# A change to a kernel

A Trainium2 kernel in raw Bass. Each change is traced through the code before it is run; then its result is given, and at the end why.

## The inputs

From the reference program:

~~~python
D_MODEL = 1024
BATCH = 1
SEQ = 256
DEPTH = 1
GRID_W = 64
ATTN_HEADS = 8
HEAD_DIM = 64
ATTN_WIDTH = ATTN_HEADS * HEAD_DIM
WIN_ROWS = 8
WIN_COLS = 16
Q_COLS = 16
BAND_COLS = 2 * WIN_COLS
CONV_WIDTH = D_MODEL - ATTN_WIDTH
CONV_K = 31
IN_WIDTH = 3 * ATTN_WIDTH + 2 * CONV_WIDTH
N_EXPERTS = 16
EC_CAPACITY_FACTOR = 2
EXPERT_FF = 2048
NORM_EPS = 1e-6
CTX_LEN = 256
N_ADA = 6
DIFF_HEADS = 8
DIFF_DH = 64
Q_W = 2 * DIFF_HEADS * DIFF_DH
K_W = 2 * DIFF_HEADS * DIFF_DH
V_W = DIFF_HEADS * 2 * DIFF_DH
ATTN_OUT = V_W
Q_BLK = 128
ROPE_BASE = 10000.0
SGU_CHUNK = 128
SGU_GROUPS = 8
SGU_W = 1024
SGU_GROUP_W = SGU_W // SGU_GROUPS
Z_W = 2 * SGU_W
GATE_W = 2 * D_MODEL
IN_W = Q_W + K_W + V_W + Z_W + GATE_W
PEER_HEADS = 8
PEER_N_KEYS = 128
PEER_N_EXPERTS = PEER_N_KEYS * PEER_N_KEYS
PEER_TOPK = 16
PEER_PK_DIM = 128
PEER_Q_DIM = 2 * PEER_PK_DIM
PEER_BLK = 128
RMS_EPS = 1e-6
_drawn_inputs = setup_inputs
def setup_inputs(seed=0):
    out = dict(first_inputs(seed))
    for name, value in second_inputs(seed + 1).items():
        if name != "x":
            out[name + "_2"] = value
    return out
def setup_inputs(seed=0):
    import zlib
    import numpy as np
    out = dict(_drawn_inputs(seed))
    spreads = {}
    factors = {'rpb': 3.313,
     'conv_ln_g': 3.01,
     'conv_ln_b': 3.164,
     'attn_out_g': 3.298,
     'conv_out_g': 3.202,
     'norm2_g': 4.326,
     'g_pre_mix_2': 6.353,
     'g_post_mix_2': 7.188,
     'g_pre_ffn_2': 2.728,
     'g_post_ffn_2': 8.0,
     'b_gate_2': 8.0,
     'lambda_q1_2': 4.053,
     'lambda_k1_2': 2.784,
     'lambda_q2_2': 8.0,
     'lambda_k2_2': 8.0,
     'subln_g_2': 8.0,
     'sgu_ln_g_2': 8.0,
     'sgu_ln_b_2': 8.0,
     'sgu_b_2': 8.0}
    for name, (base, spread) in spreads.items():
        noise = np.random.default_rng([zlib.crc32(name.encode()), seed]).standard_normal(out[name].shape)
        drawn = base * np.exp(spread * noise) if base else spread * noise
        out[name] = __import__('jax').numpy.asarray(drawn.astype(out[name].dtype))
    for name, factor in factors.items():
        out[name] = (out[name] * factor).astype(out[name].dtype)
    return out
~~~

## The kernel

This version passes the check below. Parts that the changes do not touch are left out, as marked.

~~~python
import concourse.bass as bass
import concourse.mybir as mybir
import numpy as np
F32 = mybir.dt.float32
U32 = mybir.dt.uint32
ALU = mybir.AluOpType
ACT = mybir.ActivationFunctionType
AX = mybir.AxisListType.X
MULT, ADD, SUB, MAX, EQ = ALU.mult, ALU.add, ALU.subtract, ALU.max, ALU.is_equal
NS = 6
SLOT = 4096
NARENA = 25904
PACK = [
# ... lines 14 to 36 left out
    def hit(self, owner, kind, *key, also=(), by=1):
        assert self.owner.setdefault(kind, owner) == owner, kind
        self.n[kind] = self.n.get(kind, 0) + by
        for name in ((kind, *key), *also):
            if self.dry:
                assert name not in self.value, name
                self.value[name] = kind, self.n[kind]
            else:
                assert self.value[name] == (kind, self.n[kind]), name
        return self.sem(kind), by
# ... lines 47 to 49 left out
    def wait_ge(self, *event):
        if event and not self.ev.dry:
            kind, n = self.ev.value[event]
            if self.seen.get(kind, 0) < n:
                self.eng.wait_ge(self.ev.sem(kind), n)
                self.seen[kind] = n
    def hit(self, *event, also=(), by=1):
        return self.ev.hit(self.own, *event, also=also, by=by)
    def step(self, ins):
        self.n += 1
        ins.then_inc(self.ev.sem(self.own), 1)
    def wait_step(self):
        if self.seen.get(self.own, 0) < self.n:
            self.eng.wait_ge(self.ev.sem(self.own), self.n)
            self.seen[self.own] = self.n
# ... lines 65 to 75 left out
        self.ids, self.n, self.last = list(range(8)), 0, {}
    def use(self, *group, at=None):
        b = at
        if at is None:
            b = self.ids[self.n % len(self.ids)]
            self.n += 1
        before = self.last.get(b, ())
        self.last[b] = group
        self.of[group] = b
        return b, before
    def at(self, *group):
        return self.of.get(group, 0)
def build(nc, D, out):
    from contextlib import ExitStack
    ctx = ExitStack()
    with ctx:
        PK = ctx.enter_context(nc.sbuf_tensor("PK", [128, NPACK], F32))
        AR = ctx.enter_context(nc.sbuf_tensor("AR", [128, NARENA + NS * SLOT], F32))
        PS = ctx.enter_context(nc.psum_tensor("PS", [128, 8, 512], F32))
        ev = Events(lambda name: ctx.enter_context(nc.semaphore(name)))
        banks = Banks()
        def pk(name):
            o, n = OFF[name]
            return PK[:, o:o + n]
        def ar(off, *shape):
            n = 1
            for s in shape:
                n *= s
            t = AR[:, off:off + n]
            if len(shape) == 2:
                return t.rearrange("p (a b) -> p a b", a=shape[0])
            if len(shape) == 3:
                return t.rearrange("p (a b c) -> p a b c", a=shape[0], b=shape[1])
            return t
        ident, ones = pk("ident"), pk("ones")
# ... lines 111 to 116 left out
        X, XN, HT, MOD, SM = ar(0, 2, 1024), ar(2048, 2, 1024), ar(4096, 8, 256), ar(6144, 48, 2), ar(6240, 208)
        W0 = 6448
        taken = [0]
        def small(n):
            taken[0] += n
            assert taken[0] <= 208
            return SM[:, taken[0] - n:taken[0]]
        ss1, ssc, ssa, ss2, lm, ss3, ss4 = small(2), small(2), small(2), small(2), small(4), small(2), small(2)
        COL = small(64).rearrange("p (q j) -> p q j", q=8)
# ... lines 126 to 131 stand in the diff
        o += 3072 + 1144
        DW, SQ, S1, PT = ar(o, 4, 256), ar(o + 1024, 4, 256), ar(o + 2048, 4, 2, 256), ar(o + 4096, 2, 2, 256)
        AT, MT = ar(o + 5120, 2, 512), ar(o + 6144, 8, 256)
        MR, SCP = ar(NARENA - 1280, 1024), ar(NARENA - 256, 8, 32)
        TMPR, MX, LS, BIAS = ar(o + 9472, 256), ar(o + 9728, 32), ar(o + 9760, 16), ar(o + 9776, 8, 512)
        JQ = S1[:, :, :, :].rearrange("p r a k -> p r (a k)")
        KCT, VC = ar(W0, 8, 256), ar(W0 + 2048, 2, 1024)
        o = W0 + 4096
        LATER, OH = ar(o, 8, 384), ar(o + 4096, 2, 512)
        FIRST = ar(NARENA - 1280, 8, 128)
# ... lines 142 to 150 stand in the diff
        LG, AFT, TV, TI, TF = ar(o, 2, 16), ar(o + 32, 2, 256), ar(o + 544, 32), ar(o + 576, 32).bitcast(U32), ar(o + 608, 32)
        CR, BD, REP, msk = ar(o + 640, 512), ar(SPARE + 4096, 16, 32), ar(o + 1152, 2, 4, 32), ar(o + 1472, 2)
        HCT, CX = ar(o + 1536, 8, 256), ar(o + 3584, 2, 1024)
# ... lines 154 to 159 left out
        YB, BG, BU, BH, BE = [0, 1, 2, 3], 4, 5, 6, 7
        BB = BU
# ... lines 162 to 167 left out
        DM, PAIRSUM, OYT = pk("wr").rearrange("p (x d) -> p x d", x=16), pk("wr"), HT
# ... lines 169 to 177 left out
        same32, fold, PART = pk("same32"), cw[:, 0:64].rearrange("p (m t) -> p m t", m=2), ar(o + 10240, 4, 512)
        BV, EI = ar(o + 6144, 16, 16), ar(o + 6400, 16, 16).bitcast(U32)
        DOT, WT, GT, SMX = ar(o + 6656, 16, 16), ar(o + 6912, 16, 16), ar(o + 8192, 16, 16), ar(o + 8448, 16, 4)
# ... lines 181 to 183 left out
        PAIRS = ["q", "k", "v", "z0", "z2", "ga", "gs"]
        QX2 = QX.rearrange("p a h t -> p a (h t)")
        INTO = {"q": QX2, "k": Y, "v": VX, "z0": U, "z2": VV, "ga": GA, "gs": TMPG}
        def part_of(m, a, n):
            return INTO[m][:, a, n * 512:(n + 1) * 512]
        P6, SA, SB, SA0, SA1, S50, S51 = range(15, 22)
# ... lines 190 to 192 left out
        IN = {}
        def weight(name, n):
            return D[name][n].rearrange("p (j n) -> p j n", j=8)
        def mixer_order():
# ... lines 197 to 255 left out
            for n in range(257):
# ... lines 257 to 274 left out
                if n == 253:
                    todo.append(("part", 1))
            assert not late
            return todo
# ... lines 279 to 286 stand in the diff
            free = {o + 21504: ("zn", 1)}
            for i, event in ((2, ("wq", 0, 0)), (0, ("w_bs", 0, 1)), (1, ("w_bs", 1, 1))):
                free.update({k: ("used", *event) for k in halves[i]})
# ... lines 290 to 306 left out
        def tensor(pe, w):
            banks.start()
            def turn(by, tag, src, strided, a, *after, second=None):
# ... lines 310 to 579 left out
            for e in range(16):
                for name, bk in (("gate", BG), ("upw", BU)):
                    _, before = banks.use("silu" if bk == BG else "hid", e, at=bk)
                    w.wait_ge(*before)
                    for c in range(4):
# ... lines 585 to 605 left out
                        x.then_inc(*w.hit("mm", *key, also=[("used", *key)]))
# ... lines 607 to 620 left out
            def down(dc, i, blk):
                q = QUADS[dc][i]
                key = ("down", dc, q, blk)
                b = BH + i % 2
                if blk == 0:
                    _, before = banks.use("eo", dc, q, at=b)
# ... lines 627 to 717 stand in the diff
                b, before = banks.use("kq", x, n, a)
                w.wait_ge(*before)
# ... lines 720 to 724 left out
            def rest(m, a):
                key = ("w_in2", m, a if m in ("z0", "ga", "gs") else 0)
                to = [banks.use("joined", m, n, a) for n in range(2)]
                r = PAIRS.index(m)
                w.wait_ge("biasb")
                for n in range(2):
# ... lines 731 to 733 left out
                    pe.matmul(PS[:, b, :], same32[p, r:r + 1].broadcast_to([32, 128]), BIASB[p, :], start=True, stop=False)
                w.wait_ge("in", *key)
# ... lines 736 to 743 stand in the diff
                    b, before = banks.use("zmix", a, q)
                    w.wait_ge(*before)
# ... lines 746 to 890 left out
        def vector(v, w):
# ... lines 892 to 961 left out
                        v.tensor_scalar(AT[:, a, h * 64:(h + 1) * 64], PS[:, banks.at("at", h, 1), a * 64:(a + 1) * 64],
                                        LS[:, 2 * h + a:2 * h + a + 1], None, MULT).then_inc(*w.hit("at", h, a))
# ... lines 964 to 995 left out
                v.scalar_tensor_tensor(x, PS[:, banks.at("x1", q, n, a), :], scale[:, a:a + 1], x, MULT, ADD).then_inc(
                    *w.hit("x1", q, n, a))
# ... lines 998 to 1061 left out
            for part, lo, hi in ((0, 0, 4), (1, 4, 16)):
                v.tensor_tensor(BD[0:16, lo:hi, :], TF[0:16, :].unsqueeze(1).broadcast_to([16, hi - lo, 32]),
                                ident[0:16, lo:hi].unsqueeze(2).broadcast_to([16, hi - lo, 32]), MULT).then_inc(*w.hit("bd", part))
            def picked(part, lo, hi):
                w.wait_ge("mm", "oh", part)
                for a in range(2):
                    v.tensor_scalar(OH[:, a, lo:hi], PS[:, banks.at("oh", part, 1), 0:hi - lo], pk("iota_p")[:, a:a + 1], None, EQ).then_inc(
                        *w.hit("oh", part, a))
            picked(0, 0, 128)
            v.tensor_copy(REP[0:16, 0, :, :], TF[0:16, :].unsqueeze(1).broadcast_to([16, 4, 32])).then_inc(*w.hit("rep", 0))
            v.tensor_copy(REP[0:16, 1, :, :], TV[0:16, :].unsqueeze(1).broadcast_to([16, 4, 32])).then_inc(*w.hit("rep", 1))
            for c in range(4):
                w.wait_ge("mr_row", 5 if c > 1 else 4)
                w.wait_ge("mm", "xs", c)
                v.tensor_tensor(FIRST[:, 2 * c:2 * c + 2, :], PS[:, YB[c], 0:256].rearrange("p (j t) -> p j t", j=2),
                                pk("g2")[:, 2 * c:2 * c + 2].unsqueeze(2).broadcast_to([128, 2, 128]), MULT).then_inc(*w.hit("xs", c))
                if c == 0:
                    picked(1, 128, 512)
            w.wait_ge("mm", "ig")
            for g in range(4):
# ... lines 1082 to 1090 stand in the diff
                for k, m, i, gain in ((0, 8, 0, "gpre"), (1, 8, 1, "gpre"), (2, 32, 0, "gpf")):
                    w.step(v.tensor_scalar(COL[:, k, :], MOD[:, m:m + 8, i], 1.0, None, ADD))
                    w.wait_step()
# ... lines 1094 to 1098 left out
                v.tensor_copy(COL[:, 7, :], MOD[:, 24:32, 0]).then_inc(*w.hit("col"))
# ... lines 1100 to 1114 left out
            for e in range(16):
                r = e % 2
                w.wait_ge("silu", e)
                w.wait_ge("mm", "upw", e, 3)
# ... lines 1119 to 1123 left out
                if e < 4:
                    j = 2 * e
                    w.wait_ge("mm", "xsv", j)
                    v.tensor_scalar(LATER[:, j, :], PS[:, banks.at("xsv", j), 0:384], pk("g2")[:, j:j + 1], None, MULT).then_inc(
# ... lines 1128 to 1134 left out
            w.wait_ge("in", "final_g")
            w.wait_ge("mm", "upw", 15, 3)
            for q in range(4):
# ... lines 1138 to 1206 stand in the diff
                w.step(v.tensor_tensor(ss3, ss3, ss3a, ADD))
                w.wait_step()
                rstd1("x3", ss3, ss3, 1, 1e-6)
                rstd2("x3", ss3)
                w.wait_ge("rstd", "x3")
                for i in range(2):
                    v.tensor_scalar(X[:, i, :], XG[:, i, :], ss3[:, i:i + 1], None, MULT).then_inc(*w.hit("x3", i))
            def rest(m, a):
# ... lines 1215 to 1221 stand in the diff
                r = a
                src = part_of(x, a, n)
                w.wait_ge("joined", x, n, a)
                if (x, n) != ("k", 0):
                    w.wait_ge("mm", "kq", *{("k", 1): ("k", 0), ("q", 0): ("k", 1), ("q", 1): ("q", 0)}[x, n], a)
                w.wait_ge("mm", "moved", "h3", 1)
# ... lines 1228 to 1238 left out
            def zn1():
                for a in range(2):
                    m = smv[:, 2 * a:2 * a + 1]
                    w.wait_ge("z", "z2", 1, a)
# ... lines 1243 to 1470 left out
        def scalar(act, w):
# ... lines 1472 to 1568 left out
            for a in range(2):
                i = act.activation(LG[:, a, :], PS[:, banks.at("lg"), a * 16:(a + 1) * 16], ACT.Exp, scale=ss2[:, a:a + 1],
                                   bias=lm[:, 2 + a:3 + a], accum_out=lm[:, a:a + 1])
# ... lines 1572 to 1584 left out
            for e in range(16):
# ... lines 1586 to 1592 left out
                act.activation(SG, PS[:, BG, :], ACT.Silu).then_inc(*w.hit("silu", e))
# ... lines 1594 to 1597 left out
                if e < 4:
                    j = 2 * e + 1
                    w.wait_ge("mm", "xsa", j)
                    act.activation(LATER[:, j, :], PS[:, banks.at("xsa", j), 0:384], ACT.Copy, scale=pk("g2")[:, j:j + 1]).then_inc(
                        *w.hit("xsa", j))
                w.wait_ge("mm", "hdt", e)
                act.copy(HDT[e].rearrange("p a b -> p (a b)"), PS[:, BH, :]).then_inc(*w.hit("hdt", e))
                if e == 1:
                    w.wait_ge("lamdot")
                    act.activation(lam[:, 0:2], lam[:, 0:2], ACT.Exp).then_inc(*w.hit("lamexp"))
                    w.wait_ge("in", "ctx")
                    for a in range(2):
# ... lines 1610 to 1650 stand in the diff
                    i = act.activation(HT[:, j, a * 128:(a + 1) * 128], PS[:, banks.at("moved", tag, a, 1), (j - 4) * 128:(j - 3) * 128],
                                       ACT.Identity, scale=scale[:, j:j + 1], bias=bias[:, j:j + 1])
# ... lines 1653 to 1664 stand in the diff
                if m in ("q", "k", "v"):
                    return
                for n in range(2):
# ... lines 1668 to 1674 left out
            def rope(x, n, a):
                dst = KX[:, 4 * n:4 * n + 4, a * 128:(a + 1) * 128] if x == "k" else QX[:, a, 4 * n:4 * n + 4, :]
                w.wait_ge("mm", "kq", x, n, a)
                w.wait_ge("x3", 1)
                act.copy(dst, PS[:, banks.at("kq", x, n, a), :].rearrange("p (j t) -> p j t", j=4)).then_inc(*w.hit("kq", x, n, a))
            def zn1():
                for a in range(2):
                    w.wait_ge("zc", a)
                    act.activation(Y[:, a, :], VV[:, a, :], ACT.Square, accum_out=smv[:, 4 + a:5 + a]).then_inc(*w.hit("sumsq", "zv", a))
# ... lines 1684 to 1686 left out
            def att_exp(ix):
                for q in range(2):
# ... lines 1689 to 1691 left out
                    act.activation(PP[:, ix % 2, q, :], PS[:, banks.at("exp", ix, q), :], ACT.Exp, bias=DM[:, ix, 2 + q:3 + q], scale=0.125,
                                   accum_out=LSUM[:, 2 * ix + q:2 * ix + q + 1]).then_inc(*w.hit("exp", ix, q))
# ... lines 1694 to 1758 left out
            def part(a):
# ... lines 1760 to 1762 left out
            def leave(a):
# ... lines 1764 to 1766 left out
                for m in range(2):
                    w.wait_ge("mm", "leave", a, m)
                    act.activation(QP[a][:, 4 * m:4 * m + 4, :].rearrange("p a t -> p (a t)"), PS[:, banks.at("leave", a, m), :], ACT.Square,
                                   accum_out=SMX[:, a, 2 + m:3 + m]).then_inc(*w.hit("sumsq", "out", a, m))
# ... lines 1771 to 1779 left out
        def gpsimd(pool, w):
            pool.memset(UP, 0.0).then_inc(*w.hit("up0"))
            pool.memset(SCP, 0.0).then_inc(*w.hit("scp0"))
            def ada_rows(p):
                for half in range(2):
                    w.wait_ge("mr", p, half)
                    for i in range(2):
                        r = 64 * half + 8 * p + 4 * i
                        pool.dma_start(CR[r:r + 4, :], row_buffer(p, half)[i::32, :]).then_inc(
# ... lines 1789 to 1794 stand in the diff
            def row(ix, k):
                off, free = ROWS[ix, k]
# ... lines 1797 to 1804 left out
        def sync(sp, w):
            user, turn, ids = {}, [0], [list(range(NS))]
            def load(slot, key, src, *shape, count=None):
                n = 1
                for s in shape:
                    n *= s
                dst = AR[:, place[slot]:place[slot] + n]
                if len(shape) == 2:
                    dst = dst.rearrange("p (a b) -> p a b", a=shape[0])
                elif len(shape) == 3:
                    dst = dst.rearrange("p (a b c) -> p a b c", a=shape[0], b=shape[1])
                IN[key] = dst
                if slot in user:
                    w.wait_ge("used", *user[slot])
                own = COUNT.get(slot, slot) if count is None else count
                sp.dma_start(dst, src).then_inc(*w.hit(f"slot{own}", *key, also=[("in", *key)], by=16))
                user[slot] = key
            def ring(key, src, *shape):
                slot = ids[0][turn[0] % len(ids[0])]
                turn[0] += 1
                load(slot, key, src, *shape)
# ... lines 1826 to 1828 left out
            def ahead(key, src, *shape):
                load(next(first), key, src, *shape)
# ... lines 1831 to 1853 left out
            w.wait_ge("sumsq", "attn", 1)
            load(NS + 6, ("upw", 0, 3), columns("upw", 0, 3), 2, 2048)
            ahead(("gate", 0, 2), columns("gate", 0, 2), 2, 2048)
            w.wait_ge("mm", "x1", 0, 1, 1)
# ... lines 1858 to 1864 left out
            for e in range(1, 16):
# ... lines 1866 to 1872 left out
                elif 4 <= e < 8:
                    if e == 4:
                        w.wait_ge("mm", "xsa", 7)
# ... lines 1876 to 1912 stand in the diff
                elif stage == "bs" and x[1] == 0:
                    square(("w_bs", *x), "w_branch_sgu_2", x[0])
                elif stage == "take" and x[0] == 0:
                    for n in range(2):
# ... lines 1917 to 1948 left out
        def _(eng):
            sync(nc.sync, Waits(eng, ev, "sp"))
        @block.tensor
        def _(eng):
# ... lines 1953 to 1969 left out
def host(inp):
# ... lines 1971 to 2008 left out
    arrays = {"pk": np.ascontiguousarray(np.concatenate([parts[n] for n, _ in PACK], 1))}
# ... lines 2010 to 2016 left out
    bias = flatb[:, idx]
# ... lines 2018 to 2021 left out
    for n in ("w_in", "w_ada_2"):
        arrays[n] = chunks(g[n][0], True)
# ... lines 2024 to 2033 stand in the diff
        gate[2 * n:2 * n + 2, 5] = g["b_gate_2"][0][n * 512:(n + 1) * 512]
        gate[2 * n:2 * n + 2, 6] = g["b_gate_2"][0][1024 + n * 512:1536 + n * 512]
# ... lines 2036 to 2039 left out
def kernel(**inputs):
# ... lines 2041 to 2043 left out
    arrays = host(inputs)
    D = {k: nc.dram_tensor(f"in_{k}", a.shape, mybir.dt.from_np(a.dtype), kind="ExternalInput").ap() for k, a in arrays.items()}
# ... lines 2046 to 2049 left out
~~~

## The check

Each version is built for the chip and then run in the instruction-level simulator with its race detector on. The run must end, and the outputs must be finite and agree with the reference within bounds. A version can fail by a data race, a semaphore race, a deadlock, NaN or inf, wrong values, a read of memory that it has not written, or a refusal by the build. The simulator fills memory that was never written with NaN and refuses most reads of bytes that still belong to an earlier tile. The race detector takes semaphore waits and drains, with what follows from them, as order. Queue order serves between TensorE's matmuls and transposes, except in the row-tile case below; on another engine it does not order a compute instruction's write after an earlier compute instruction's read, whatever the distance. It also counts as data races, when nothing orders them, two engines on one PSUM bank and 32-partition quadrant, reads included; two matmuls from different row tiles of one tiling mode into one bank and quadrant; and two Pool instructions in which different Q7 cores both read or both write the same 16 partitions, the cores being counted from each operand's start partition. A wait on an engine's compute instruction covers its earlier compute instructions. Most reads of SBUF or PSUM bytes last written under another tensor's name are refused, padding included.

## Change 1, to the kernel above

~~~diff
--- before.py
+++ after.py
@@ -126,6 +126,7 @@
         lam, ssx, smv, ss2b = small(4), small(2), small(8), small(1)
         LSUM, SSO, sub8, ssy, ss5, ss6, s8 = small(32), small(16), small(8), small(4), small(2), small(2), small(4)
         IGQ, ss3a, ss4a, s8a = small(8).rearrange("p (q k) -> p q k", q=2), small(2), small(2), small(2)
+        SQ3, SQ4 = small(6).rearrange("p (a q) -> p a q", a=2), small(6).rearrange("p (a q) -> p a q", a=2)
         lamc = lam[:, 2:3]
         o = W0
         QT, KT, VT, UP = ar(o, 4, 256), ar(o + 1024, 4, 256), ar(o + 2048, 2, 512), ar(o + 3072, 4, 286)
@@ -142,9 +143,9 @@
         XS = [(FIRST if e < 4 else LATER)[:, :, 32 * (e % 4 if e < 4 else e - 4):][:, :, 0:32] for e in range(16)]
         PLACES = [o, o + 5120, 4096]
         SG, HID = ar(o + 6144, 512), ar(o + 6656, 512)
-        GEQ, SHZ, BGT = ar(3072, 4, 256), ar(2048, 4, 63), ar(2304, 512)
+        GEQ, SHZ, BGT = ar(3072, 4, 256), ar(2048, 6, 63), ar(2432, 512)
         HDT = [ar(o + (16384, 18432, 12288, 14336)[e // 4] + e % 4 * 512, 4, 128) for e in range(16)]
-        JUNK, BIASB, EO = ar(o + 20480, 512), ar(o + 20992, 512), ar(o + 22528, 2, 512)
+        JUNK, BIASB, EO = ar(o + 20480, 2, 256), ar(o + 20992, 512), ar(o + 22528, 2, 256)
         XG = ar(o, 2, 1024)
         o += 7680
         SPARE = o + 1536
@@ -279,8 +280,41 @@
         ORDER = mixer_order()
         HEADS = [tuple(x) for stage, *x in ORDER if stage == "qm"]
         RING = [5, 2, 3, 4]
-        QUADS = [[0, 1, 2, 3], [2, 3, 0, 1]]
-        AHEAD = [(m, n) for m in ("k", "q", "v", "z2", "z0", "ga", "gs") for n in range(2)]
+        QUADS = [[0, 1, 2, 3]] * 3 + [[2, 3, 0, 1]]
+        AHEAD = [[]] + [[(m, q) for m in ("k", "q", "v", "z2", "z0")] for q in range(3)]
+        AHEAD[3] += [(m, q) for m in ("ga", "gs") for q in range(3)]
+        FIRST_PART, LAST_PART = AHEAD[1][0], AHEAD[3][-1]
+        def expert_order():
+            todo, pre = [], 0
+            for dc in range(4):
+                pieces = [(m, n, q) for m, q in AHEAD[dc] for n in range(2)]
+                total, done = len(pieces), 0
+                for b in range(16):
+                    if dc < 3:
+                        upto = total * (b - 2) // 13 if b > 2 else 0
+                    else:
+                        upto = (10 * (b - 2) // 5 if b < 8 else 10 + 12 * (b - 7) // 8) if b > 2 else 0
+                    here = pieces[done:upto]
+                    news = [(m, q) for m, n, q in here if n == 0]
+                    if dc < 3:
+                        for x in news:
+                            todo.append(("pre", pre, *x))
+                            pre += 1
+                    todo.append(("down", dc, *divmod(b, 4)))
+                    if dc == 3:
+                        for x in news:
+                            todo.append(("pre", pre, *x))
+                            pre += 1
+                    if b % 4 == 0 and b + dc:
+                        todo.append(("spread", *divmod(4 * dc + b // 4 - 1, 4)))
+                    if b == 2 and dc:
+                        todo.append(("turn", dc - 1))
+                    todo += [("piece", *x) for x in here]
+                    done = upto
+                assert done == total
+            todo += [("bias",), ("spread", 3, 3), ("biasb",)]
+            return todo
+        PHASE = expert_order()
         ROWS = {}
         def row_places():
             halves = [[NARENA + i * SLOT, NARENA + i * SLOT + 2048] for i in RING]
@@ -627,91 +661,85 @@
                     w.wait_ge(*before)
                     w.wait_ge("hdt", 4 * q + 3)
                 w.wait_ge("in", *key)
-                fq, sh = divmod(blk, 2)
-                for s2 in range(2):
+                for sh in range(4):
                     for g in range(4):
-                        x = pe.matmul(PS[32 * g:32 * g + 32, b, :], HDT[4 * q + g][:, 2 * sh + s2, fq * 32:(fq + 1) * 32], IN[key][:, g, s2, :],
-                                      start=(blk == 0 and s2 == 0), stop=(blk == 7 and s2 == 1), skip_group_check=True)
-                x.then_inc(*w.hit("mm", *key, also=[("used", *key)] + [("mm", "eo", dc, q)] * (blk == 7)))
+                        x = pe.matmul(PS[32 * g:32 * g + 32, b, 0:256], HDT[4 * q + g][:, sh, blk * 32:(blk + 1) * 32], IN[key][:, g, sh, :],
+                                      start=(blk == 0 and sh == 0), stop=(blk == 3 and sh == 3), skip_group_check=True)
+                x.then_inc(*w.hit("mm", *key, also=[("used", *key)] + [("mm", "eo", dc, q)] * (blk == 3)))
             def spread(dc, i):
                 q = QUADS[dc][i]
+                y = YB[2 + dc % 2]
+                if i == 0:
+                    _, before = banks.use("x2", dc, 1, at=y)
+                    w.wait_ge(*before)
                 w.wait_ge("geq", q)
                 w.wait_ge("eo", dc, q)
                 for a in range(2):
-                    y = YB[2 * dc + a]
-                    if i == 0:
-                        _, before = banks.use("x2", dc, a, at=y)
-                        w.wait_ge(*before)
-                    x = pe.matmul(PS[:, y, :], GEQ[:, q, a * 128:(a + 1) * 128], EO[:, i % 2, :], start=(i == 0), stop=(i == 3),
-                                  skip_group_check=True)
+                    x = pe.matmul(PS[:, y, a * 256:(a + 1) * 256], GEQ[:, q, a * 128:(a + 1) * 128], EO[:, i % 2, :], start=(i == 0),
+                                  stop=(i == 3), skip_group_check=True)
                     if i == 3 and a == 0:
                         x.then_inc(*w.hit("mm", "y", dc, a))
-                x.then_inc(*w.hit("mm", "spread", dc, q, also=[("mm", "y", dc, 1)] * (i == 3)))
-            def half_turn(a):
-                b, before = banks.use("half", a)
+                x.then_inc(*w.hit("mm", "spread", dc, i, also=[("mm", "y", dc, 1)] * (i == 3)))
+            def quarter_turn(dc):
+                b, before = banks.use("half", dc)
                 w.wait_ge(*before)
-                w.wait_ge("xg", 0, a)
-                for j in range(4):
-                    x = pe.transpose(PS[:, b, j * 128:(j + 1) * 128], XG[:, a, j * 128:(j + 1) * 128], ident)
-                x.then_inc(*w.hit("mm", "half", a))
-            def ahead(m, n, a):
-                key = ("pre", m, n)
-                b, before = banks.use("part", m, n, a)
-                w.wait_ge(*before)
-                w.wait_ge("in", *key)
-                w.wait_ge("half", a)
-                for j in range(4):
-                    x = pe.matmul(PS[:, b, :], HT[:, j, a * 128:(a + 1) * 128], IN[key][:, j, :], start=(j == 0), stop=(j == 3))
-                if a == 0:
-                    r = PAIRS.index(m)
-                    if (m, n) == AHEAD[0]:
+                for a in range(2):
+                    w.wait_ge("xg", dc, a)
+                    for j in (2 * dc, 2 * dc + 1):
+                        x = pe.transpose(PS[:, b, (j % 2 * 2 + a) * 128:(j % 2 * 2 + a + 1) * 128], XG[:, a, j * 128:(j + 1) * 128], ident)
+                x.then_inc(*w.hit("mm", "half", dc))
+            def piece(m, n, q):
+                key = ("pre", m, q)
+                r = PAIRS.index(m)
+                for a in range(2):
+                    b, before = banks.use("part", m, n, q, a)
+                    w.wait_ge(*before)
+                    w.wait_ge("in", *key)
+                    w.wait_ge("half", q)
+                    for j in range(2):
+                        x = pe.matmul(PS[:, b, :], HT[:, 2 * q + j, a * 128:(a + 1) * 128], IN[key][:, n, j, :], start=(j == 0), stop=(j == 1))
+                    if a == 0:
+                        x.then_inc(*w.hit("mm", "part", m, n, q, a))
+                if n:
+                    if (m, q) == FIRST_PART:
                         w.wait_ge("shz")
                         _, before = banks.use("bsum", at=BB)
                         w.wait_ge(*before)
-                    r = 2 * r + n
-                    for j in range(4):
-                        pe.matmul(PS[32 * j:32 * j + 32, BB, :], SHZ[:, j, 31 - r:63 - r], IN[key][:, j, :], start=((m, n) == AHEAD[0]),
-                                  stop=((m, n) == AHEAD[-1]), skip_group_check=True)
-                x.then_inc(*w.hit("mm", "part", m, n, a, also=[("used", *key)] if a else ()))
+                    for j in range(2):
+                        for nn in range(2):
+                            g = 2 * nn + j
+                            i = pe.matmul(PS[32 * g:32 * g + 32, BB, :], SHZ[:, 2 * q + j, 31 - r:63 - r], IN[key][:, nn, j, :],
+                                          start=((m, q) == FIRST_PART), stop=((m, q) == LAST_PART), skip_group_check=True)
+                    x = i
+                x.then_inc(*w.hit("mm", "part", m, n, q, 1, also=[("used", *key)] if n else ()))
             def bias_pairs():
                 b, before = banks.use("bias4")
                 w.wait_ge(*before)
                 w.wait_ge("bsum")
                 w.wait_ge("pairsum")
                 pe.matmul(PS[:, b, :], PAIRSUM, BIASB, start=True, stop=True).then_inc(*w.hit("mm", "bias4"))
-            for i in range(4):
-                for blk in range(8):
-                    down(0, i, blk)
-                    if i and blk == 0:
-                        spread(0, i - 1)
-            spread(0, 3)
-            banks.ids = [BG, YB[0], YB[1]]
-            todo = [(m, n, a) for m, n in AHEAD for a in range(2)]
-            for i in range(4):
-                for blk in range(8):
-                    down(1, i, blk)
-                    if i and blk == 0:
-                        spread(1, i - 1)
-                    if (i, blk) == (0, 1):
-                        half_turn(0)
-                        half_turn(1)
-                    elif (i, blk) > (0, 1) and todo:
-                        ahead(*todo.pop(0))
-                    if (i, blk) == (3, 6):
-                        bias_pairs()
-            assert not todo
-            spread(1, 3)
+            for stage, *x in PHASE:
+                if stage == "down":
+                    if x == [1, 0, 0]:
+                        banks.ids = [BG, YB[0], YB[1]]
+                    down(*x)
+                elif stage == "spread":
+                    spread(*x)
+                elif stage == "turn":
+                    quarter_turn(*x)
+                elif stage == "piece":
+                    piece(*x)
+                elif stage == "bias":
+                    bias_pairs()
             keep_busy("norm", n=8, at=BG)
             banks.ids = list(range(8))
             h2m = [[("turned", "h3", a), ("moved", "h3", a)] for a in range(2)]
             def norm_turn(a):
-                for tag, j0 in (("turned", 4), ("moved", 6)):
+                for tag, j in (("turned", 6), ("moved", 7)):
                     b, before = banks.use(tag, "h3", a)
                     w.wait_ge(*before)
                     w.wait_ge("xn4", a)
-                    for j in (j0, j0 + 1):
-                        x = pe.transpose(PS[:, b, (j - j0) * 128:(j - j0 + 1) * 128], XN[:, a, j * 128:(j + 1) * 128], ident)
-                    x.then_inc(*w.hit("mm", tag, "h3", a))
+                    pe.transpose(PS[:, b, 0:128], XN[:, a, j * 128:(j + 1) * 128], ident).then_inc(*w.hit("mm", tag, "h3", a))
                 if a == 0:
                     keep_busy("turn", n=2)
             def rope(x, n, a):
@@ -736,8 +764,8 @@
                 for event in h2m[a]:
                     w.wait_ge(*event)
                 for n in range(2):
-                    for j in range(4, 8):
-                        x = pe.matmul(PS[:, to[n][0], :], HT[:, j, a * 128:(a + 1) * 128], IN[key][:, n, j - 4, :], start=False, stop=(j == 7))
+                    for j in (6, 7):
+                        x = pe.matmul(PS[:, to[n][0], :], HT[:, j, a * 128:(a + 1) * 128], IN[key][:, n, j - 6, :], start=False, stop=(j == 7))
                     x.then_inc(*w.hit("mm", "rest", m, n, a, also=[("used", *key)] if n and (a or m in ("z0", "ga", "gs")) else ()))
             def zmix(a):
                 for q in range(2):
@@ -1082,9 +1110,9 @@
                 p = slice(32 * g, 32 * g + 32)
                 v.tensor_copy(IGQ[p, :, :], PS[p, banks.at("ig"), 0:32].rearrange("p (q k g) -> p q k g", q=2, g=4)[:, :, :, g]).then_inc(
                     *w.hit("igq", g, also=[("ig",)] if g == 3 else ()))
+            w.wait_ge("msk")
             for g in range(4):
-                v.tensor_copy(PAIRSUM[:, 32 * g:32 * g + 32].rearrange("p (u r) -> p u r", u=2),
-                              pk("same32")[:, g // 2::2].unsqueeze(1).broadcast_to([128, 2, 16])).then_inc(
+                v.tensor_scalar(PAIRSUM[:, 32 * g:32 * g + 32], pk("same32"), msk[:, g // 2:g // 2 + 1], None, MULT).then_inc(
                     *w.hit("pairsum_part", g, also=[("pairsum",)] if g == 3 else ()))
             def columns():
                 w.wait_ge("mod", 5)
@@ -1138,69 +1166,90 @@
                 w.wait_ge("igq", 3)
                 v.tensor_scalar(GEQ[:, q, :], pk("iota_t"), IGQ[:, 0, q:q + 1], IGQ[:, 1, q:q + 1], EQ, MULT).then_inc(*w.hit("geq", q))
             w.wait_ge("shz0")
-            v.tensor_copy(SHZ[:, :, 31:32], COL[:, 5, 0:4].unsqueeze(2)).then_inc(*w.hit("shz"))
+            v.tensor_copy(SHZ[:, :, 31:32], COL[:, 5, 0:6].unsqueeze(2)).then_inc(*w.hit("shz"))
             def gathered(dc, i):
-                q = QUADS[dc][i]
-                w.wait_ge("mm", "eo", dc, q)
-                if dc or i > 1:
-                    w.wait_ge("mm", "spread", *((dc, QUADS[dc][i - 2]) if i > 1 else (0, QUADS[0][2 + i])))
-                v.tensor_copy(EO[:, i % 2, :], PS[:, BH + i % 2, :]).then_inc(*w.hit("eo", dc, q))
+                t = 4 * dc + i
+                w.wait_ge("mm", "eo", dc, QUADS[dc][i])
+                if t > 1:
+                    w.wait_ge("mm", "spread", *divmod(t - 2, 4))
+                v.tensor_copy(EO[:, i % 2, :], PS[:, BH + i % 2, 0:256]).then_inc(*w.hit("eo", dc, QUADS[dc][i]))
             def block_out(dc, a):
-                x = X[:, a, dc * 512:(dc + 1) * 512]
+                x = X[:, a, dc * 256:(dc + 1) * 256]
                 w.wait_ge("mm", "y", dc, a)
-                v.tensor_tensor(x, x, PS[:, YB[2 * dc + a], :], ADD).then_inc(*w.hit("x2", dc, a))
+                v.tensor_tensor(x, x, PS[:, YB[2 + dc % 2], a * 256:(a + 1) * 256], ADD).then_inc(*w.hit("x2", dc, a))
             def gained(dc, a):
-                f = slice(dc * 512, (dc + 1) * 512)
+                f = slice(dc * 256, (dc + 1) * 256)
                 w.wait_ge("in", "final_g")
                 w.wait_ge("x2", dc, a)
                 v.tensor_tensor(XG[:, a, f], X[:, a, f], IN["final_g",][:, f], MULT).then_inc(
-                    *w.hit("xg", dc, a, also=[("used", "final_g")] if dc and a else ()))
+                    *w.hit("xg", dc, a, also=[("used", "final_g")] if dc == 3 and a else ()))
+            def quarter_turn(dc):
+                w.wait_ge("mm", "half", dc)
+                v.tensor_tensor(HT[:, 2 * dc:2 * dc + 2, :], PS[:, banks.at("half", dc), :].rearrange("p (j t) -> p j t", j=2),
+                                COL[:, 0, 2 * dc:2 * dc + 2].unsqueeze(2).broadcast_to([128, 2, 256]), MULT).then_inc(*w.hit("half", dc))
+            def piece(m, n, q):
+                if q:
+                    for a in range(2):
+                        d = part_of(m, a, n)
+                        w.wait_ge("mm", "part", m, n, q, a)
+                        w.wait_ge("part", m, n, q - 1, a)
+                        v.tensor_tensor(d, d, PS[:, banks.at("part", m, n, q, a), :], ADD).then_inc(*w.hit("summed", m, n, q, a, also=[("part", m, n, q, a)]))
+            def first_sums():
+                for a in range(2):
+                    w.wait_ge("sumsq", "x3", 2, a)
+                    w.wait_ge("sumsq", "x4", 2, a)
+                    w.step(v.tensor_reduce(ss3a[:, a:a + 1], SQ3[:, a, :], AX, ADD))
+                    w.step(v.tensor_reduce(ss4a[:, a:a + 1], SQ4[:, a, :], AX, ADD))
+                    w.wait_step()
+                    w.step(v.tensor_scalar(s8a[:, a:a + 1], ss3a[:, a:a + 1], 1e-6, 1e-12, MULT, ADD))
+                    w.wait_step()
+                    v.tensor_tensor(s8a[:, a:a + 1], s8a[:, a:a + 1], ss4a[:, a:a + 1], ADD).then_inc(*w.hit("pre8", a))
+            def bias_sum():
+                w.wait_ge("mm", "part", LAST_PART[0], 1, LAST_PART[1], 1)
+                v.tensor_copy(BIASB, PS[:, BB, :]).then_inc(*w.hit("bsum"))
+            def bias_block():
+                w.wait_ge("mm", "bias4")
+                w.wait_ge("in", "b_gate")
+                v.tensor_tensor(BIASB, PS[:, banks.at("bias4"), :], BGT, ADD).then_inc(*w.hit("bsum", 4, also=[("bias4",), ("biasb",)]))
             def both_norms(a):
                 s3, s4 = ss3[:, a:a + 1], ss4[:, a:a + 1]
-                w.wait_ge("sumsq", "x3", 1, a)
+                w.wait_ge("sumsq", "x3", 3, a)
                 w.wait_ge("pre8", a)
                 w.step(v.scalar_tensor_tensor(s8[:, a:a + 1], s3, 1e-6, s8a[:, a:a + 1], MULT, ADD))
-                w.wait_ge("sumsq", "x4", 1, a)
+                w.wait_ge("sumsq", "x4", 3, a)
                 w.wait_step()
                 v.tensor_tensor(s4, s4, s8[:, a:a + 1], ADD).then_inc(*w.hit("mean", ("x4", a)))
                 rstd2(("x4", a), s4)
                 w.wait_ge("rstd", ("x4", a))
-                v.tensor_scalar(XN[:, a, 512:1024], XG[:, a, 512:1024], s4, None, MULT).then_inc(*w.hit("xn4", a))
-            for i in range(4):
-                gathered(0, i)
-            for a in range(2):
-                block_out(0, a)
-                gained(0, a)
-            for a in range(2):
-                w.wait_ge("mm", "half", a)
-                v.tensor_tensor(HT[:, 0:4, a * 128:(a + 1) * 128], PS[:, banks.at("half", a), :].rearrange("p (j t) -> p j t", j=4),
-                                COL[:, 0, 0:4].unsqueeze(2).broadcast_to([128, 4, 128]), MULT).then_inc(*w.hit("half", a))
-            for a in range(2):
-                w.wait_ge("sumsq", "x3", 0, a)
-                w.wait_ge("sumsq", "x4", 0, a)
-                w.step(v.tensor_scalar(s8a[:, a:a + 1], ss3a[:, a:a + 1], 1e-6, 1e-12, MULT, ADD))
-                w.wait_step()
-                v.tensor_tensor(s8a[:, a:a + 1], s8a[:, a:a + 1], ss4a[:, a:a + 1], ADD).then_inc(*w.hit("pre8", a))
-            for i in range(4):
-                if i == 3:
-                    w.wait_ge("mm", "part", *AHEAD[-1], 1)
-                    v.tensor_copy(BIASB, PS[:, BB, :]).then_inc(*w.hit("bsum"))
-                    w.wait_ge("mm", "bias4")
-                    w.wait_ge("in", "b_gate")
-                    v.tensor_tensor(BIASB, PS[:, banks.at("bias4"), :], BGT, ADD).then_inc(*w.hit("bias4", also=[("biasb",)]))
-                gathered(1, i)
-            block_out(1, 0)
-            gained(1, 0)
-            block_out(1, 1)
+                v.tensor_scalar(XN[:, a, 768:1024], XG[:, a, 768:1024], s4, None, MULT).then_inc(*w.hit("xn4", a))
+            for stage, *x in PHASE:
+                if stage == "bias":
+                    bias_sum()
+                elif stage == "spread":
+                    dc, i = x
+                    gathered(dc, i)
+                    if i == 3 and dc < 3:
+                        for a in range(2):
+                            block_out(dc, a)
+                            gained(dc, a)
+                elif stage == "turn":
+                    quarter_turn(*x)
+                    if x == [2]:
+                        first_sums()
+                elif stage == "piece":
+                    piece(*x)
+            block_out(3, 0)
+            gained(3, 0)
+            block_out(3, 1)
+            bias_block()
             both_norms(0)
-            gained(1, 1)
+            gained(3, 1)
             def norm_turn(a):
-                d = HT[:, 4:6, a * 128:(a + 1) * 128]
+                d = HT[:, 6, a * 128:(a + 1) * 128]
                 w.wait_ge("mm", "turned", "h3", a)
-                w.step(v.tensor_tensor(d, PS[:, banks.at("turned", "h3", a), 0:256].rearrange("p (j t) -> p j t", j=2),
-                                       COL[:, 0, 4:6].unsqueeze(2).broadcast_to([128, 2, 128]), MULT))
-                w.wait_step()
-                v.tensor_tensor(d, d, COL[:, 5, 4:6].unsqueeze(2).broadcast_to([128, 2, 128]), ADD).then_inc(*w.hit("turned", "h3", a))
+                w.wait_ge("col")
+                v.tensor_scalar(d, PS[:, banks.at("turned", "h3", a), 0:128], COL[:, 0, 6:7], COL[:, 5, 6:7], MULT, ADD).then_inc(
+                    *w.hit("turned", "h3", a))
                 if a == 0:
                     both_norms(1)
             def x3():
@@ -1215,7 +1264,7 @@
                 for n in range(2):
                     d = part_of(m, a, n)
                     w.wait_ge("mm", "rest", m, n, a)
-                    w.wait_ge("part", m, n, a)
+                    w.wait_ge("part", m, n, 2, a)
                     v.scalar_tensor_tensor(d, d, ss4[:, a:a + 1], PS[:, banks.at("joined", m, n, a), :], MULT, ADD).then_inc(
                         *w.hit("joined", m, n, a))
             def rope(x, n, a):
@@ -1610,41 +1659,39 @@
                         act.activation(CX[:, a, :], IN["ctx",][:, a, :], ACT.Square, accum_out=ssx[:, a:a + 1]).then_inc(
                             *w.hit("sumsq", "cx", a))
                     root("cx", ssx)
-            def junk(dc, a, gained):
-                if dc == 0:
-                    if a or gained:
-                        w.wait_ge("sumsq", "x3" if gained else "x4", 0, a if gained else 0)
-                    return JUNK
-                if (a, gained) == (1, 0):
-                    w.wait_ge("sumsq", "x4", 0, 1)
-                    return JUNK
-                if a:
-                    w.wait_ge("sumsq", "x3", 1, 0)
-                return ar(4096 + (gained - a) * 512, 512)
             def squares(dc, a):
-                f = slice(dc * 512, (dc + 1) * 512)
-                s3 = (ss3 if dc else ss3a)[:, a:a + 1]
+                f = slice(dc * 256, (dc + 1) * 256)
+                s3 = ss3[:, a:a + 1] if dc == 3 else SQ3[:, a, dc:dc + 1]
                 w.wait_ge("x2", dc, a)
-                act.activation(junk(dc, a, 0), X[:, a, f], ACT.Square, scale=1.0 / 32, accum_out=s3).then_inc(*w.hit("sumsq", "x3", dc, a))
+                if dc + a:
+                    w.wait_ge("sumsq", "x3", *((dc, 0) if a else (dc - 1, 1)))
+                act.activation(JUNK[:, 0, :], X[:, a, f], ACT.Square, scale=1.0 / 32, accum_out=s3).then_inc(*w.hit("sumsq", "x3", dc, a))
             def gained_squares(dc, a):
-                f = slice(dc * 512, (dc + 1) * 512)
-                s4 = (ss4 if dc else ss4a)[:, a:a + 1]
+                f = slice(dc * 256, (dc + 1) * 256)
+                s4 = ss4[:, a:a + 1] if dc == 3 else SQ4[:, a, dc:dc + 1]
                 w.wait_ge("xg", dc, a)
-                act.activation(junk(dc, a, 1), XG[:, a, f], ACT.Square, scale=1.0 / 32, accum_out=s4).then_inc(*w.hit("sumsq", "x4", dc, a))
-                if dc:
+                if dc + a:
+                    w.wait_ge("sumsq", "x4", *((dc, 0) if a else (dc - 1, 1)))
+                act.activation(JUNK[:, 1, :], XG[:, a, f], ACT.Square, scale=1.0 / 32, accum_out=s4).then_inc(*w.hit("sumsq", "x4", dc, a))
+                if dc == 3:
                     root(("x4", a), s4)
-            for a in range(2):
-                squares(0, a)
-                gained_squares(0, a)
-            for m, n in AHEAD:
-                for a in range(2):
-                    w.wait_ge("mm", "part", m, n, a)
-                    act.copy(part_of(m, a, n), PS[:, banks.at("part", m, n, a), :]).then_inc(*w.hit("part", m, n, a))
+            def piece(m, n, q):
+                if q == 0:
+                    for a in range(2):
+                        w.wait_ge("mm", "part", m, n, q, a)
+                        act.copy(part_of(m, a, n), PS[:, banks.at("part", m, n, q, a), :]).then_inc(*w.hit("part", m, n, q, a))
+            for stage, *x in PHASE:
+                if stage == "spread" and x[1] == 3 and x[0] < 3:
+                    for a in range(2):
+                        squares(x[0], a)
+                        gained_squares(x[0], a)
+                elif stage == "piece":
+                    piece(*x)
             act.activation(s8[:, 2:3], ident[:, 0:1], ACT.Sqrt)
             for a in range(2):
-                squares(1, a)
+                squares(3, a)
                 if a == 0:
-                    gained_squares(1, 0)
+                    gained_squares(3, 0)
             def moved(tag, a, scale, bias):
                 w.wait_ge("mm", "moved", tag, a, 1)
                 for j in range(4, 8):
@@ -1653,12 +1700,10 @@
                 i.then_inc(*w.hit("moved", tag, a, 1))
             def norm_turn(a):
                 w.wait_ge("mm", "moved", "h3", a)
-                for j in (6, 7):
-                    i = act.activation(HT[:, j, a * 128:(a + 1) * 128], PS[:, banks.at("moved", "h3", a), (j - 6) * 128:(j - 5) * 128],
-                                       ACT.Identity, scale=COL[:, 0, j:j + 1], bias=COL[:, 5, j:j + 1])
-                i.then_inc(*w.hit("moved", "h3", a))
+                act.activation(HT[:, 7, a * 128:(a + 1) * 128], PS[:, banks.at("moved", "h3", a), 0:128],
+                               ACT.Identity, scale=COL[:, 0, 7:8], bias=COL[:, 5, 7:8]).then_inc(*w.hit("moved", "h3", a))
                 if a == 0:
-                    gained_squares(1, 1)
+                    gained_squares(3, 1)
                 else:
                     root("x3", ss3)
             def rest(m, a):
@@ -1789,6 +1834,11 @@
                             *w.hit(f"mr_row{p}", half, i, also=[("mr_row", p)] if half + i == 2 else (), by=16))
             for p in range(5):
                 ada_rows(p)
+            w.wait_ge("x1", 0, 1, 1)
+            w.step(pool.memset(msk, 0.0))
+            w.wait_step()
+            w.step(pool.memset(msk[0:64, 0:1], 1.0))
+            pool.memset(msk[64:128, 1:2], 1.0).then_inc(*w.hit("msk"))
             ada_rows(5)
             w.wait_ge("mm", "upw", 15, 3)
             pool.memset(SHZ, 0.0).then_inc(*w.hit("shz0"))
@@ -1876,37 +1926,29 @@
                     load(P6, ("ctx_k", e - 4) if e < 6 else ("ctx_v", e - 6), weight("w_kv_2", e - 4), 8, 512)
             def down(dc, i, blk):
                 q = QUADS[dc][i]
-                ring(("down", dc, q, blk), D["w_down"][dc, q, blk].rearrange("p (g s n) -> p g s n", g=4, s=2), 4, 2, 512)
-            def early(i, slot):
-                m, n = AHEAD[i]
-                load(slot, ("pre", m, n), D["w_in_2"][PAIRS.index(m), 0][:, n * 2048:(n + 1) * 2048].rearrange("p (j n) -> p j n", j=4), 4, 512)
+                ring(("down", dc, q, blk), D["w_down"][dc, q, blk].rearrange("p (g s n) -> p g s n", g=4, s=4), 4, 4, 256)
+            def early(t, m, q):
+                load((S50, S51)[t % 2], ("pre", m, q), D["w_in_2"][PAIRS.index(m), q].rearrange("p (n j c) -> p n j c", n=2, j=2), 2, 2, 512)
             ids[0], turn[0] = [2, 3, 4, 5, SA, SB], 0
             w.wait_ge("mm", "vc", 1, 1)
-            for i in range(4):
-                for blk in range(8):
-                    if (i, blk) == (0, 5):
+            for stage, *x in PHASE:
+                if stage == "pre":
+                    early(*x)
+                elif stage == "down":
+                    if x == [0, 1, 1]:
                         w.wait_ge("mm", "upw", 15, 3)
-                    if (i, blk) == (0, 6):
-                        w.wait_ge("mm", "upw", 15, 3)
+                    elif x == [0, 1, 2]:
                         load(NS + 2, ("final_g",), D["final_g"].partition_broadcast(128), 1024)
                         sp.dma_start(BGT, D["b_gate_2"]).then_inc(*w.hit("bgate", also=[("in", "b_gate")], by=16))
-                    down(0, i, blk)
-            user[SA0] = user[SA1] = user[SA]
-            user[S50] = user[S51] = user[5]
-            ids[0], turn[0] = [2, 3, 4], 0
-            for i in range(4):
-                for blk in range(8):
-                    d = 8 * i + blk
-                    if d % 2 == 0 and d < 12:
-                        early(d // 2, (SA0, SA1, S50, S51, SA0, SA1)[d // 2])
-                    elif d % 2 == 0 and 14 <= d < 2 * len(AHEAD) + 2:
-                        early(d // 2 - 1, (S50, S51)[(d // 2 - 1) % 2])
-                    down(1, i, blk)
-            user[5] = user[S51]
+                    elif x == [1, 0, 0]:
+                        user[S50] = user[S51] = user[5]
+                        ids[0], turn[0] = [2, 3, 4], 0
+                    down(*x)
+            user[5] = user[S50]
             turn[0], ids[0] = 0, RING
             for stage, *x in ORDER:
                 if stage == "rest" and (x[1] == 0 or x[0] in ("z0", "ga", "gs")):
-                    ring(("w_in2", x[0], x[1]), D["w_in_2"][PAIRS.index(x[0]), 1].rearrange("p (n j c) -> p n j c", n=2, j=4), 2, 4, 512)
+                    ring(("w_in2", x[0], x[1]), D["w_in_2"][PAIRS.index(x[0]), 3].rearrange("p (n j c) -> p n j c", n=2, j=2), 2, 2, 512)
                 elif stage == "zn1":
                     w.wait_ge("mm", "y", 1, 1)
                     load(NS + 2, ("rows",), D["rows"].partition_broadcast(128), 2, 1024)
@@ -2024,10 +2066,10 @@
     for n in ("w_branch_attn_2", "w_branch_sgu_2", "w_out_2", "peer_w_query_2"):
         arrays[n] = chunks(g[n][0], False)
     arrays["w_kv_2"] = chunks(g["w_in_2"][0][:, 1024:3072], False)
-    arrays["w_in_2"] = g["w_in_2"][0].reshape(2, 4, 128, 7, 2, 512).transpose(3, 0, 2, 4, 1, 5).reshape(7, 2, 128, 4096)
+    arrays["w_in_2"] = g["w_in_2"][0].reshape(4, 2, 128, 7, 2, 512).transpose(3, 0, 2, 4, 1, 5).reshape(7, 4, 128, 2048)
     for n in ("w_gate", "w_up"):
         arrays[n] = g[n][0]
-    arrays["w_down"] = g["w_down"][0].reshape(4, 4, 4, 128, 2, 2, 2, 512).transpose(6, 0, 2, 4, 3, 1, 5, 7).reshape(2, 4, 8, 128, 4096)
+    arrays["w_down"] = g["w_down"][0].reshape(4, 4, 4, 128, 4, 4, 256).transpose(5, 0, 2, 3, 1, 4, 6).reshape(4, 4, 4, 128, 4096)
     arrays["final_g"] = g["final_g"]
     gate = np.zeros((4, 32, 512), f)
     for n in range(2):
~~~

### Trace

1. Hunks in order.
- `SQ3`, `SQ4`: 12 more words of `SM`.
- `GEQ/SHZ/BGT/JUNK/EO`: SHZ has 6 chunks, BGT moves to 2432, JUNK and EO become 2x256.
- `QUADS/AHEAD/expert_order`: four 256-column output quarters instead of two halves, and one shared list `PHASE`.
- Tensor: `down`, `spread`, `quarter_turn`, `piece`, `bias_pairs` on banks 0-7, and `norm_turn` and `rest` with fewer chunks.
- Vector: PAIRSUM from `msk`, then `gathered`, `block_out`, `piece`, `first_sums`, `bias_sum`, `bias_block`, `both_norms`.
- Scalar: squares per quarter, copies only for q == 0.
- Pool: memsets of `msk`.
- Sync: down blocks of 4x4x256, `early` into S50/S51, `user` entries.
- Host: new layouts of `w_in_2` and `w_down`.

2. `small` space. Printed takers: 16 + 64 + 15 + 68 + 14 = 177, plus 12 gives 189, under the asserted 208. SHZ takes 2048..2426, BGT 2432..2944, GEQ starts at 3072. No overlap among them.

3. `expert_order` counts. dc = 1 and 2: 10 pieces each, `upto = 10*(b-2)//13` is 0 at b=3, 1 at b=4, 5 at b=9, 10 at b=15. dc = 3: 22 pieces, `upto` 2 at b=3, 10 at b=7, 11 at b=8, 22 at b=15. The assert holds. There are 5+5+11 = 21 `pre` loads; t=20 is last and goes to S50, which agrees with `user[5] = user[S50]`.

4. Can the sync queue deadlock? `pre` t waits for `used` of t-2. In dc 1, pre 0 comes before down b=4, pre 1 before b=6, pre 2 before b=9; pre 2 needs piece 1 of the first weight, which TensorE runs at b=5. In dc 3 the load follows its down and its target's last pieces ran a block or more before. Down loads wait for the block three earlier. Every wait points backwards in TensorE order, so no cycle here.

5. `w_down` layout. `reshape(4,4,4,128,4,4,256).transpose(5,0,2,3,1,4,6)` gives dc, q, blk, p, g, s, n with hidden index blk*512 + 4p + s. The old layout had the same index with s = 2*sh + s2 and blk = fq. `HDT[4 * q + g][:, sh, blk * 32:(blk + 1) * 32]` therefore pairs with `IN[key][:, g, sh, :]`. In bank 6 or 7 each g owns its own 32-partition quadrant, with one start each at blk 0, sh 0. That accumulation is sound.

6. `spread`. The old code chose `y = YB[2*dc+a]`, a bank per a. The new one has `y = YB[2 + dc % 2]` for both a, with
`pe.matmul(PS[:, y, a * 256:(a + 1) * 256], ..., start=(i == 0), stop=(i == 3), skip_group_check=True)`.
Question: do the two groups disturb each other? By hand for dc = 0, bank 2:
- i=0, a=0: start clears the bank's bits, writes columns 0..255, sets their bits.
- i=0, a=1: start is true again. The Trainium skill's PSUM page says a `first_mm` matmul clears the written bits of the whole 2 KiB bank on the quadrants it touches, whichever columns it writes. The output spans all 128 partitions, so the bits of columns 0..255 are cleared; the data stays. Columns 256..511 are written and set.
- i=1, a=0: start false, bits of columns 0..255 clear, so it overwrites. The sum from i=0 is lost. Bits set again.
- i=1, a=1: bits set, adds.
- i=2, i=3: both add.

At the end columns 0..255 hold quads i=1..3 only; columns 256..511 hold all four. `skip_group_check` leaves no printed check against it. The same page says that no error is raised in such a case.

7. Does anything restore the lost term? `block_out(dc, a)` adds `PS[:, YB[2 + dc % 2], a * 256:(a + 1) * 256]` to X once. Nothing else reads EO of i=0: `GEQ` and `EO[:, 0, :]` are used only in `spread`, and EO's slot is rewritten at t=2. So tokens 0..127 lose the experts of quad 0 in columns of dc 0..2, and of quad 2 in dc 3. That is a quarter of the expert outputs for half of the tokens, finite and passed on through x3 and x4. Where those gates are zero nothing is lost, but such sparsity cannot cover 4 of 16 experts over 128 tokens.

8. `bsum` bank 5. Start is true for ("k",0) only, and the four matmuls have g = 2*nn + j = 0, 2, 1, 3, each its own quadrant. Each clears just its own quadrant, in contrast to step 6. PAIRSUM then sums groups 0,1 into rows of groups 0,1 and groups 2,3 likewise, matching BGT's `gate[2*n:2*n+2]`.

9. `piece` accumulation across q. q=0 is copied by ScalarE into `part_of`, q=1 and q=2 are added by VectorE behind `w.wait_ge("part", m, n, q - 1, a)`. For q=2 that name resolves to the kind `summed`, VectorE's own semaphore, so a real wait covers the read after write. Rotating banks 4, 0, 1 wait for their last release.

10. `rows` load keeps `w.wait_ge("mm", "y", 1, 1)`, now only the second quarter, whereas EO is read until spread(3,3). Does it race? `load` first waits for `("used", "final_g")`, if that is still the slot's user, and this fires with gained(3,1), after block_out(3,1), which waits for `mm y 3 1`. Order follows from that wait.

11. `msk`: memset, `wait_step`, then two memsets on disjoint partitions 0..63 and 64..127, with VectorE waiting for `msk`. JUNK halves each wait on the previous square. EO reuse waits for spread t-2, which is two steps back over two slots.

12. Weighing. One fault is certain on every schedule: the second `start` in one bank in `spread`, because TensorE runs the two matmuls in order. It yields finite wrong sums with no error. No race, cycle or unwritten read emerged from the printed lines, and all operands of the new instructions are legal on their engines. The forecast is that the run ends and the outputs disagree with the reference.

Verdict before the run: it gives wrong values (chance of passing: 4 in 100).

### Result

The version failed with a data race.

~~~text
PsumBankConflict: PSUM bank conflict (core 0): DVE READ(PS) and the earlier PE WRITE(PS) both use PSUM bank 2, partitions 0-31, and nothing orders them: the earlier instruction is PE instruction #1971 and engine DVE is only synchronized with PE instructions through #1970.
Prior Instruction I-2886 :  PE Matmult out=[dt.float32@PS_set+1280:[[4096, 128], [1, 256]]] in=[dt.float32@AR_set+33328:[[50480, 128], [1, 256]], dt.float32@AR_set+3968:[[50480, 128], [1, 128]]] start_tensor_calc=False stop_tensor_calc=True tile_size=(128, 128) tile_position=(0, 0)  update:S[s_mm]++1
Current Instruction I-8225 : DVE TensorTensor wait:S[s_mm]>=262 out=[dt.float32@AR_set:[[50480, 128], [1, 256]]] in=[dt.float32@AR_set:[[50480, 128], [1, 256]], dt.float32@PS_set+1024:[[4096, 128], [1, 256]]] op=AluOpType.add  update:S[s_x2]++1
~~~

## Trying a fix

The message sets DVE's `block_out(0, 0)`, reading bank 2 from PS offset 1024, against PE instruction #1971, writing from offset 1280 in that bank. DVE's wait for `s_mm` 262 covers PE only through #1970, the a == 0 matmul carrying `("mm", "y", 0, 0)`. The change put both token halves into `YB[2 + dc % 2]`, so a wait for one half no longer frees the bank. `block_out` must wait for the a == 1 matmul, the last writer; delaying its two reads there leaves the tensor order alone. The shared bank also brings the separate fault of step 6: at i == 0 the second `start` clears the first half's written-bits, so its quad is overwritten. Only a == 0 may start; a == 1 then overwrites on clear bits.

~~~diff
--- before.py
+++ after.py
@@ -676,5 +676,5 @@
                 w.wait_ge("eo", dc, q)
                 for a in range(2):
-                    x = pe.matmul(PS[:, y, a * 256:(a + 1) * 256], GEQ[:, q, a * 128:(a + 1) * 128], EO[:, i % 2, :], start=(i == 0),
+                    x = pe.matmul(PS[:, y, a * 256:(a + 1) * 256], GEQ[:, q, a * 128:(a + 1) * 128], EO[:, i % 2, :], start=(i == 0 and a == 0),
                                   stop=(i == 3), skip_group_check=True)
                     if i == 3 and a == 0:
@@ -1176,5 +1176,5 @@
             def block_out(dc, a):
                 x = X[:, a, dc * 256:(dc + 1) * 256]
-                w.wait_ge("mm", "y", dc, a)
+                w.wait_ge("mm", "y", dc, 1)
                 v.tensor_tensor(x, x, PS[:, YB[2 + dc % 2], a * 256:(a + 1) * 256], ADD).then_inc(*w.hit("x2", dc, a))
             def gained(dc, a):
~~~

Both reads now follow the last matmul of `spread(dc, 3)`, and the bank's next writer already waits for `("x2", dc, 1)`, so each bank has one engine at a time. The wait lies in the same tensor step as before, so it adds no cycle. One start per bank keeps all four quads in both halves. What remains is whatever the early stop hid: the left-out body of `keep_busy`, which may meet the later `bias_block` read, and reused bytes. A pass is the likelier outcome. Chance of passing: 77 in 100.

The patched version passed the check.

The run confirms the patch as a whole; neither hunk was tested alone, and the patched version was not run on a chip. It cures both faults: the wait orders the read after the bank's last write, and the single start keeps the first sum. Given up is the overlap of `block_out(dc, 0)` with the a = 1 matmul. The a = 0 event stays without a printed reader, and `w.wait_ge("mm", "y", 1, 1)` before `rows` still names quarter 1.

## Why change 1 failed

The check's rule decides: two engines on one PSUM bank and quadrant need an order even at disjoint columns. The Trainium skill's PSUM page states the same for the chip. Before the change `YB[2 * dc + a]` gave each half its own bank, which made the early event safe.

A chip could go wrong here too if the accesses overlap in time: that page records `PSUM_COLLISION`, status 1004 and wrong data. The lost term would be wrong there as well.

The trace in hindsight. Step 6 found the shared bank and followed only the written bits; step 7 quoted the read in `block_out` but never asked what its wait covers. Step 12 then said that no race emerged, though the printed lines showed one: `x.then_inc(*w.hit("mm", "y", dc, a))` sits on the a = 0 matmul, before the a = 1 matmul into the same bank.

Step 4's "block three earlier" does not hold in quarter 0, whose ring has six slots; its waits still point backwards, so the conclusion stands. Step 7's loss is right: in dc 3, i = 0 is quad 2. Each half's event does come after that half's own last sum, but the a = 0 event does not come after the other half's. Step 10 rested its order on `final_g` being the slot's user, which the printed `load` supports. The wrong-value fault follows from the code but is not what the check met first; the patched version does not have it.

To carry over. When two accumulation groups are moved into one PSUM bank and quadrant, check the start flags and also every event that releases a reader after the first group, since TensorE may still be writing the second.
